# A change to a kernel

A Trainium2 kernel in raw Bass. Each change is traced through the code before it is run; then its result is given, and at the end why.

## The inputs

From the reference program:

~~~python
D_MODEL = 2048
BATCH = 1
SEQ = 1024
DEPTH = 1
HEAD_DIM = 64
MIX_WIDTH = D_MODEL
A_WIDTH = 3 * MIX_WIDTH // 8
A_HEADS = A_WIDTH // HEAD_DIM
DILATED_BRANCHES = ((128, 1), (512, 4), (2048, 16))
BAND_BLOCK = 128
B_WIDTH = MIX_WIDTH // 4
B_HEADS = B_WIDTH // HEAD_DIM
FOX_BLOCK = 128
C_VWIDTH = MIX_WIDTH - A_WIDTH - B_WIDTH
C_HEADS = 4
C_DV = C_VWIDTH // C_HEADS
C_DK = C_DV // 2
C_KWIDTH = C_HEADS * C_DK
GATE_RANK = 16
GATE_TEMP = 16.0
GLA_CHUNK = 64
RMS_EPS = 1e-6
IN_SPLITS = (A_WIDTH, A_WIDTH, A_WIDTH, A_WIDTH,
             B_WIDTH, B_WIDTH, B_WIDTH, B_WIDTH, B_HEADS,
             C_KWIDTH, C_KWIDTH, C_VWIDTH, C_VWIDTH, GATE_RANK)
IN_WIDTH = int(sum(IN_SPLITS))
SPLIT_IDX = [int(i) for i in np.cumsum(IN_SPLITS)[:-1]]
kernel_name = "hymba_style_dilated_fox_gla_hybrid"
_drawn_inputs = setup_inputs
def setup_inputs(seed: int = 0) -> dict:
    key = jax.random.key(seed)
    ks = jax.random.split(key, 13)
    nrm = jax.random.normal
    f32 = jnp.float32
    x = nrm(ks[0], (BATCH, SEQ, D_MODEL), f32)
    norm_g = 1.0 + 0.02 * nrm(ks[1], (DEPTH, D_MODEL), f32)
    w_in = nrm(ks[2], (DEPTH, D_MODEL, IN_WIDTH), f32) * D_MODEL ** -0.5
    a_q_gain = 1.0 + 0.02 * nrm(ks[3], (DEPTH, HEAD_DIM), f32)
    a_k_gain = 1.0 + 0.02 * nrm(ks[4], (DEPTH, HEAD_DIM), f32)
    b_q_gain = 1.0 + 0.02 * nrm(ks[5], (DEPTH, HEAD_DIM), f32)
    b_k_gain = 1.0 + 0.02 * nrm(ks[6], (DEPTH, HEAD_DIM), f32)
    fox_bias = (jnp.linspace(0.0, 6.0, B_HEADS, dtype=f32)[None, :]
                + 0.1 * nrm(ks[7], (DEPTH, B_HEADS), f32))
    gla_gate_up = nrm(ks[8], (DEPTH, GATE_RANK, C_KWIDTH), f32) * GATE_RANK ** -0.5
    gla_gate_bias = 0.1 * nrm(ks[9], (DEPTH, C_KWIDTH), f32)
    gla_out_gain = 1.0 + 0.02 * nrm(ks[10], (DEPTH, C_DV), f32)
    w_out = nrm(ks[11], (DEPTH, MIX_WIDTH, D_MODEL), f32) * MIX_WIDTH ** -0.5
    return {"x": x, "norm_g": norm_g, "w_in": w_in, "a_q_gain": a_q_gain,
            "a_k_gain": a_k_gain, "b_q_gain": b_q_gain, "b_k_gain": b_k_gain,
            "fox_bias": fox_bias, "gla_gate_up": gla_gate_up, "gla_gate_bias": gla_gate_bias,
            "gla_out_gain": gla_out_gain, "w_out": w_out}
def setup_inputs(seed=0):
    import zlib
    import numpy as np
    out = dict(_drawn_inputs(seed))
    spreads = {}
    factors = {'norm_g': 3.716,
     'a_q_gain': 8.0,
     'a_k_gain': 8.0,
     'b_q_gain': 8.0,
     'b_k_gain': 8.0,
     'gla_gate_bias': 3.785,
     'gla_out_gain': 8.0}
    for name, (base, spread) in spreads.items():
        noise = np.random.default_rng([zlib.crc32(name.encode()), seed]).standard_normal(out[name].shape)
        drawn = base * np.exp(spread * noise) if base else spread * noise
        out[name] = __import__('jax').numpy.asarray(drawn.astype(out[name].dtype))
    for name, factor in factors.items():
        out[name] = (out[name] * factor).astype(out[name].dtype)
    return out
~~~

## The kernel

This version passes the check below. Parts that the changes do not touch are left out, as marked.

~~~python
import concourse.bass as bass
from concourse import mybir
from contextlib import ExitStack
P = 128
SEQ = 1024
D_MODEL = 2048
KT = D_MODEL // P
NT = SEQ // P
HALF = 512
HEAD = 64
A_WIDTH = 768
B_WIDTH = 512
# ... lines 13 to 19 left out
A_PAIRS = A_WIDTH // P
B_PAIRS = B_WIDTH // P
# ... lines 22 to 32 left out
HALF_JOBS = 4
AHEAD = HALF_JOBS // 2
# ... lines 35 to 37 left out
PAIR_GROUPS = 4
# ... lines 39 to 44 left out
S_LOOP_B = S_B0 + PAIR_GROUPS
S_LAST_Z = S_LOOP_B + PAIR_GROUPS * (B_PAIRS - 1)
GROUPS = S_LAST_Z + 1
PAIRS = A_PAIRS + B_PAIRS
LAST = PAIRS - 1
Q_OUT = 4 * (GROUPS + AHEAD)
# ... lines 51 to 81 left out
MIX_SLOT = [4, 4, 5, 6, 6, 7, 8, 9, 9, 10, 10, 11, 12, 12, 13]
OUT_ORDER = list(range(LAST - 1)) + [LAST + 1, LAST + 2, LAST - 1] + list(range(LAST + 3, KT)) + [LAST]
KK_GATED = OUT_ORDER.index(LAST - 1)
MIX_LOADS = [k for k in range(0, KT, 2) if k != LAST - 1]
MIX_BUFS = 4
# ... lines 87 to 121 left out
def last_pair(pair):
    return isinstance(pair, int) and pair == LAST
# ... lines 124 to 127 left out
def build(nc, x, norm_g, w_in, a_q_gain, a_k_gain, b_q_gain, b_k_gain, fox_bias,
# ... lines 129 to 138 left out
    with ExitStack() as ctx:
# ... lines 140 to 152 left out
        act_hi = sb("act_hi", [P, KT, SEQ], F32R)
# ... lines 154 to 248 left out
        def mix_row(k):
            return vz[:] if k in (LAST - 1, LAST) else act_lo[:, k, :].bitcast(F32)
# ... lines 251 to 259 left out
        hi_done, lo_done, quarter_done, half_done, evac_done = (
            sem(n) for n in "hi_done lo_done quarter_done half_done evac_done".split())
        q_in, k_in, v_in, z_in, sq_done, sq_lo_done, ssq_done = (
            sem(n) for n in "q_in k_in v_in z_in sq_done sq_lo_done ssq_done ".split())
        normed, qh_done, ql_done, kh_done, k_other_done, kl_done, v_turned, vh_done = (
            sem(n) for n in "normed qh_done ql_done kh_done k_other_done kl_done v_turned vh_done".split())
# ... lines 266 to 269 left out
        pv_done, o_moved, o_summed, o_done, mixed_saved = (
            sem(n) for n in "pv_done o_moved o_summed o_done mixed_saved".split())
# ... lines 272 to 288 left out
        mix_hi, mix_lo, out_ready, out_summed, partial_ready, partial_summed = (
            sem(n) for n in "mix_hi mix_lo out_ready out_summed partial_ready partial_summed".split())
# ... lines 291 to 295 left out
        mix_in = [sem(f"mix_landed{i}") for i in range(MIX_BUFS)]
# ... lines 297 to 300 left out
        def _(sp):
            def load_quarter(s, kq, col):
                sp.wait_ge(lo_done, 4 * (s + AHEAD) + kq - 1)
# ... lines 304 to 357 left out
            with sp.Fori(AHEAD, C_ALONE) as s:
# ... lines 359 to 413 left out
            def load_gate(pair, row):
                saved(S_LAST_Z if last_pair(pair) else S_LOOP_A + PAIR_GROUPS * pair + 3)
                load_rows(vz[:], row, P, z_in)
            def load_q(pair, base, row):
                sp.wait_ge(qh_done, 2 * pair)
                sp.wait_ge(ql_done, 2 * pair)
                saved_of(pair, 0)
                load_rows(raw[:, 0, :], base + row, P, q_in)
            def load_k(pair, base, stride, row):
                sp.wait_ge(kh_done, 2 * pair)
                sp.wait_ge(k_other_done, 2 * pair)
                sp.wait_ge(kl_done, 2 * pair)
# ... lines 426 to 439 left out
            def store_pair(pair):
                sp.wait_ge(o_done, pair + 1)
# ... lines 442 to 466 left out
            def load_out_rows(n, kk, col):
                sp.wait_ge(lo_done, Q_OUT + n - 1)
                slot = (EARLY + kk) % 2 if not isinstance(n, int) else n % 2
                sp.dma_start(w_raw[:, slot, :], w_out_k[:, OUT_ORDER[kk], bass.ds(col, HALF)])\
# ... lines 471 to 494 left out
            def load_mixed(i):
                k = MIX_LOADS[i]
                if i >= MIX_BUFS:
                    sp.wait_ge(mix_hi, 2 * (i - MIX_BUFS) + 2)
                if k < 12:
                    sp.wait_ge(quarter_done, 3 * (S_LAST_Z + AHEAD) + k // 4 + 1)
                else:
                    sp.wait_ge(half_done, 2 * GROUPS)
                sp.dma_start(act_lo[:, k:k + 2, :].bitcast(F32), mixed[k * P:(k + 2) * P, :].rearrange("(k p) t -> p k t", p=P))\
                    .then_inc(mix_in[i % MIX_BUFS], 16)
# ... lines 505 to 512 left out
            for kq in range(3):
                load_quarter(S_LAST_Z, kq, last_column)
            load_gate(LAST - 1, last_column - P)
            sp.wait_ge(masked, ITEMS * LAST)
            load_bias(LAST, 1)
            load_quarter(S_LAST_Z, 3, last_column)
            sp.wait_ge(gla_saved, 16 * C_HEADS)
            sp.wait_ge(mixed_saved, 16 * (LAST - 1))
# ... lines 521 to 529 left out
            for n in range(2, EARLY):
                load_out_rows(n, n % (KT - 1), 0)
                if n == 6:
                    sp.wait_ge(mix_lo, KK_GATED + 1)
                    load_gate(LAST, last_column)
                if n == 7:
                    sp.wait_ge(silu_done, LAST)
# ... lines 537 to 585 left out
                sp.wait_ge(out_saved[t], 16 * (OUT_CG + 1))
        @block.gpsimd
        def _(pool):
            pool.memset(eps_col[:], EPS).then_inc(eps_ready, 1)
            pool.memset(ident[:], 0.0).then_inc(consts, 1)
            pool.memset(causal[:], 0.0).then_inc(consts, 1)
            pool.memset(half_ones[:], 0.0).then_inc(consts, 1)
            pool.memset(ws_st[:, :, :].bitcast(F32), 0.0).then_inc(ws_zeroed, 1)
            pool.wait_ge(consts, 3)
            pool.affine_select(out=ident[:], in_=ident[:], compare_op=ALU.not_equal, fill=1.0, base=0,
                                   pattern=[[-1, P]], channel_multiplier=1).then_inc(consts, 1)
            pool.affine_select(out=causal[:], in_=causal[:], compare_op=ALU.is_ge, fill=FAR, base=0,
                                   pattern=[[-1, P]], channel_multiplier=1).then_inc(consts, 1)
            pool.wait_ge(consts, 5)
            pool.memset(half_ones[0:HEAD, 0:HEAD], 1.0).then_inc(consts, 1)
            pool.wait_ge(consts, 6)
            pool.memset(half_ones[HEAD:P, HEAD:P], 1.0).then_inc(consts, 1)
            pool.wait_ge(consts, 7)
            pool.iota(dist_i[:], [[-1, SEQ]], base=(NT - 1) * P, channel_multiplier=1).then_inc(consts, 1)
            pool.wait_ge(x_turned, 4 * NT)
            pool.memset(gate_raw, 0.0).then_inc(gate_zeroed, 1)
            pool.wait_ge(c_done, 1)
            pool.wait_ge(small_saved, 16)
            pool.wait_ge(c_saved, 16)
            pool.wait_ge(gate_lows, 2)
            pool.wait_ge(gate_saved, 16)
            pool.memset(level_mask[:, :, :], 1.0).then_inc(levels_ready, 1)
            pool.wait_ge(levels_ready, 1)
            for l in range(LEVELS):
                b = 1 << l
                v = level_mask[:, l, :].rearrange("p (n r) -> p n r", r=b)
                pool.affine_select(out=v, in_=v, compare_op=ALU.is_ge, fill=0.0, base=0,
                                       pattern=[[-2 * b, HEAD // b], [0, b]], channel_multiplier=1)\
                                       .then_inc(levels_ready, 1)
            pool.wait_ge(levels_ready, 1 + LEVELS)
            for l in range(LEVELS):
                b = 1 << l
                v = level_mask[:, l, :].rearrange("p (n r) -> p n r", r=b)
                pool.affine_select(out=v, in_=v, compare_op=ALU.is_ge, fill=0.0, base=b - 1,
                                       pattern=[[2 * b, HEAD // b], [0, b]], channel_multiplier=-1)\
                                       .then_inc(levels_ready, 1)
            pool.memset(k_level[:, :, :], 0.0).then_inc(levels_ready, 1)
            pool.wait_ge(levels_ready, 2 + 2 * LEVELS)
            def gla_head(c):
                pool.wait_ge(gla_scaled, c + 1)
                pool.wait_ge(gla_k_in, 16 * (c + 1))
                for l in range(LEVELS):
                    b, n = 1 << l, LEVELS * c + l
                    pool.wait_ge(gla_lv, n - 1 if l >= 2 else LEVELS * c)
                    pool.wait_ge(gla_decay, n + 1)
                    pool.tensor_tensor(q_level[:, l % 2, :].rearrange("p (n r) -> p n r", r=b),
                                           blocks(g_q, b)[:, :, 1, :], blocks(g_t[:, l % 2, :], b)[:, :, 1, :],
                                           ALU.mult).then_inc(gla_ql, 1)
                    pool.tensor_tensor(blocks(k_level[:, l % 2, :], b)[:, :, 0, :], blocks(g_k, b)[:, :, 0, :],
                                           blocks(g_t[:, l % 2, :], b)[:, :, 0, :], ALU.mult).then_inc(gla_kl, 1)
                pool.wait_ge(gla_vt, 4 * (c + 1))
                pool.wait_ge(gla_eb, c + 1)
                pool.tensor_tensor(q_carry, g_q, g_t[:, 0, :], ALU.mult).then_inc(gla_qe, 1)
                pool.wait_ge(gla_le, c + 1)
                pool.tensor_tensor(k_carry, g_k, g_t[:, 1, :], ALU.mult).then_inc(gla_ke, 1)
                pool.wait_ge(gla_sigmoid, c + 1)
                pool.tensor_tensor(g_z[:, :, :], g_z[:, :, :], g_t[:, :, :], ALU.mult).then_inc(gla_silu, 1)
            gla_head(0)
            with pool.Fori(1, C_HEADS) as c:
                gla_head(c)
            def low_parts(pair, h):
                own, other = slice(h * HEAD, (h + 1) * HEAD), slice((1 - h) * HEAD, (2 - h) * HEAD)
                if not first_pair(pair):
                    pool.wait_ge(s_done, ITEMS * (pair - 1) + NT * (h + 1))
                pool.wait_ge(qh_done, 2 * pair + h + 1)
                pool.tensor_tensor(q_st[other, h, :], raw[own, 0, :], q_st[own, h, :].bitcast(F32),
                                   ALU.subtract).then_inc(ql_done, 1)
                pool.wait_ge(kh_done, 2 * pair + h + 1)
                pool.tensor_tensor(k_lo[own, h, :], raw[own, 1, :], k_hi[own, h, :].bitcast(F32),
                                   ALU.subtract).then_inc(kl_done, 1)
            pool.wait_ge(gla_out, 2 * C_HEADS)
            for h in range(2):
                pool.memset(k_lo[(1 - h) * HEAD:(2 - h) * HEAD, h, :].bitcast(F32), 0.0).then_inc(k_zeroed, 1)
            for h in range(2):
                low_parts(0, h)
# ... lines 666 to 671 stand in the diff
                slot = kq % 2
                if kq == 1:
                    act.wait_ge(half_done, 2 * s)
                if kq >= 2:
                    act.wait_ge(quarter_done, 3 * (s + AHEAD) + kq - 1)
                act.wait_ge(w_in_sem[slot], 16 * (2 * (s + AHEAD) + kq // 2 + 1))
                act.activation(w_hi[:, slot, :], w_raw[:, slot, :], ACT.Copy).then_inc(hi_done, 1)
            def split_hi_half(n, kq):
                slot = kq % 2
                if kq == 1 and n > 0:
                    act.wait_ge(half_done, n)
                if kq >= 2:
                    act.wait_ge(quarter_done, 3 * n + kq - 1)
                act.wait_ge(w_in_sem[slot], 16 * (2 * n + kq // 2 + 1))
                act.activation(w_hi[:, slot, :], w_raw[:, slot, :], ACT.Copy).then_inc(hi_done, 1)
            def split_hi_out(cg, kk):
                slot = (EARLY + kk) % 2
                if kk == 1:
                    if isinstance(cg, int) and cg == 1:
                        act.wait_ge(partial_ready, NT)
                    else:
                        act.wait_ge(out_ready, NT * (cg - 1))
                else:
                    act.wait_ge(quarter_done, 3 * (GROUPS + AHEAD) + EARLY - len(ROUNDS) + (KT - 1) * (cg - 1) + kk - 1 + (kk == 0))
                act.wait_ge(w_in_sem[slot], 16 * (2 * (GROUPS + AHEAD) + (KT // 2) * (cg - 1) + (EARLY + kk) // 2 + 1))
                act.activation(w_hi[:, slot, :], w_raw[:, slot, :], ACT.Copy).then_inc(hi_done, 1)
            def split_hi_early(n):
                r, kk = (n - 2) // (KT - 1), (n - 2) % (KT - 1)
                if n == 1:
                    act.wait_ge(half_done, 2 * GROUPS)
                elif kk == KT - 2:
                    act.wait_ge(partial_ready, ROUNDS[r][-1] + 1)
                else:
                    act.wait_ge(quarter_done, 3 * (GROUPS + AHEAD) + (KT - 2) * r + kk + 1)
                act.wait_ge(w_in_sem[n % 2], 16 * (2 * (GROUPS + AHEAD) + n // 2 + 1))
                act.activation(w_hi[:, n % 2, :], w_raw[:, n % 2, :], ACT.Copy).then_inc(hi_done, 1)
            def evac(s, th):
                act.wait_ge(half_done, 2 * s + th + 1)
                act.wait_ge(proj_saved[th], 16 * s)
                act.activation(stage[:, th, :], bank[th][:], ACT.Copy).then_inc(evac_done, 1)
            def save(s, row):
                for th in range(2):
                    act.wait_ge(evac_done, 2 * s + th + 1)
                    act.dma_start(proj[bass.ds(row, P), th * HALF:(th + 1) * HALF], stage[:, th, :])\
                        .then_inc(proj_saved[th], 16)
            def group(s, row, steps):
                for slot in range(8):
                    if slot % 2 == 0:
                        split_hi(s, slot // 2 + 1)
                    if slot == 7:
                        evac(s, 0)
                    steps(slot)
                evac(s, 1)
                save(s, row)
            act.add_instruction(mybir.InstLoadActFuncSet(name=nc.get_next_instruction_name(), act_func_set_id=LN_EXP_SET))
            act.wait_ge(eps_ready, 1)
            def row_scale(t):
                act.wait_ge(x_in[t % X_BUFS], 16 * (t // X_BUFS + 1))
                act.activation(junk[:], x_buf[t % X_BUFS], ACT.Square, accum_out=x_ssq[:, t:t + 1])\
                    .then_inc(x_squared, 1)
                act.wait_ge(x_squared, t + 1)
                act.activation(x_log[:, t:t + 1], x_ssq[:, t:t + 1], ACT.Ln, scale=1.0 / D_MODEL,
                               bias=eps_col[:]).then_inc(x_logged, 1)
                act.wait_ge(x_logged, t + 1)
                act.activation(x_rstd[:, t:t + 1], x_log[:, t:t + 1], ACT.Exp, scale=-0.5).then_inc(x_rooted, 1)
            def turned_hi(t):
                for b in range(4):
                    act.wait_ge(x_turned, 4 * t + b + 1)
                    act.activation(act_hi[:, 4 * b:4 * b + 4, t * P:(t + 1) * P],
                                   turn_banks[b].rearrange("p (k t) -> p k t", k=4), ACT.Copy).then_inc(x_hi_done, 1)
            def evac_half(n):
                act.wait_ge(half_done, n + 1)
                if n >= 2:
                    act.wait_ge(proj_saved[n % 2], 16 * (n // 2))
                act.activation(stage[:, n % 2, :], bank[n % 2][:], ACT.Copy).then_inc(evac_done, 1)
                act.wait_ge(evac_done, n + 1)
                act.dma_start(proj[COL_CQ + (n % 2) * P:COL_CQ + (n % 2 + 1) * P, (n // 2) * HALF:(n // 2 + 1) * HALF],
                              stage[:, n % 2, :]).then_inc(proj_saved[n % 2], 16)
            row_scale(0)
            for t in range(1, 4):
# ... lines 752 to 773 left out
            act.activation(ws_st[:, :, 0:SMALL], ws_raw[:, :, :], ACT.Copy).then_inc(ws_hi_done, 1)
# ... lines 775 to 778 left out
            act.activation(ident_r[:], ident[:], ACT.Copy).then_inc(rounded_consts, 1)
            act.activation(causal_r[:], causal[:], ACT.Copy).then_inc(rounded_consts, 1)
            act.activation(half_ones_r[:], half_ones[:], ACT.Copy).then_inc(rounded_consts, 1)
            act.wait_ge(small_done, 1)
            act.activation(small[:], scores[SMALL_LO:STACK, :], ACT.Copy).then_inc(small_moved, 1)
# ... lines 784 to 801 left out
            act.activation(gate_split.bitcast(F32R), gate_raw, ACT.Copy).then_inc(gate_rounded, 1)
            with act.Fori(AHEAD, C_ALONE) as s:
                group(s, COL_CQ + s * P, lambda slot: None)
            def gla_steps(c, slot):
# ... lines 806 to 819 left out
                if slot == G_TURN_V:
                    for i in range(4):
                        act.wait_ge(gla_vt, 4 * c + i + 1)
                        act.activation(v_rows[:, 2 * i:2 * i + 2, :],
                                       banks[2 + i][:, 0:2 * C_DV].rearrange("p (t v) -> p t v", t=2), ACT.Copy)\
# ... lines 825 to 830 left out
                if slot == G_TURN_K:
                    for i in range(2):
                        act.wait_ge(gla_kt, 2 * c + i + 1)
                        act.activation(k_rows[:, 4 * i:4 * i + 4, :],
                                       banks[6 + i][:, 0:4 * C_DK].rearrange("p (t d) -> p t d", t=4), ACT.Copy)\
# ... lines 836 to 843 left out
                if slot == G_OUT:
                    for i in range(4):
                        act.wait_ge(gla_o, 4 * c + i + 1)
                        act.activation(o_rows[:, 2 * i:2 * i + 2, :],
                                       banks[2 + i][:, 0:2 * C_DV].rearrange("p (t v) -> p t v", t=2), ACT.Copy)\
# ... lines 849 to 884 left out
                act.wait_ge(ssq_logged, 4 * pair + 2 * i + 2)
                act.activation(sq_wide, sq_wide, ACT.Exp, scale=-0.5).then_inc(root_done, 1)
            def stack(pair, h):
                own = slice(h * HEAD, (h + 1) * HEAD)
                if not first_pair(pair):
                    act.wait_ge(s_done, ITEMS * (pair - 1) + NT * (h + 1))
                act.wait_ge(normed, 2 * (pair + 1))
                act.activation(q_st[own, h, :], raw[own, 0, :], ACT.Copy).then_inc(qh_done, 1)
                act.activation(k_hi[own, h, :], raw[own, 1, :], ACT.Copy).then_inc(kh_done, 1)
            def values(pair, b):
                act.wait_ge(pv_done, ITEMS * pair)
                act.wait_ge(v_turned, 2 * pair + b + 1)
                act.activation(v_st[:, :, 4 * b:4 * b + 4, 0:HEAD],
                               side[:].rearrange("p (t h c) -> p h t c", t=4, h=2), ACT.Copy).then_inc(vh_done, 1)
            def gate(pair):
                to = last_gate[:] if last_pair(pair) else sq_wide
                act.wait_ge(z_bounded, pair + 1)
                act.activation(to, to, ACT.Exp, scale=-1.0).then_inc(gate_chain, 1)
                act.wait_ge(gate_chain, 2 * pair + 1)
                act.activation(to, to, ACT.Ln, bias=1.0).then_inc(gate_chain, 1)
                act.wait_ge(gate_chain, 2 * pair + 2)
                act.activation(to, to, ACT.Exp, scale=-1.0).then_inc(sigmoid_done, 1)
            def score(pair, j):
                n = (j % NT + 1) * P
                act.wait_ge(masked, ITEMS * pair + j + 1)
                act.activation(prob[:, j % 2, 0:n], prob[:, j % 2, 0:n], ACT.Exp, scale=-1.0, bias=neg_max[:, j:j + 1],
                                   accum_out=denom[:, j:j + 1]).then_inc(exp_done, 1)
            def turn(pair, j):
                n = (j % NT + 1) * P
                act.wait_ge(pv_done, ITEMS * pair + j)
                act.wait_ge(t_done, ITEMS * pair + j + 1)
                act.activation(pt_hi[:, 0:n], turned[:, 0:n], ACT.Copy).then_inc(pth_done, 1)
            def product(pair, j):
                if j % 4 == 3:
                    h, u = j // NT, j // 4
                    own, other = slice(h * HEAD, (h + 1) * HEAD), slice((1 - h) * HEAD, (2 - h) * HEAD)
                    cols = slice((u % 2) * HALF, (u % 2 + 1) * HALF)
                    if u == 0 and not first_pair(pair):
                        act.wait_ge(o_done, pair)
                    act.wait_ge(pv_done, ITEMS * pair + j + 1)
                    act.activation(o_full[own, cols], pv[other, :], ACT.Copy).then_inc(o_moved, 1)
            def steps_at(pair, slot, has_next=True):
                for name, j in steps_of(pair, slot):
                    if name == "values":
                        values(pair, j)
                    elif name == "product":
                        product(pair, j)
                    elif name == "turn":
                        turn(pair, j)
                    elif name == "score":
                        score(pair, j)
                    elif name == "stack1":
                        stack(pair, 1)
                    elif name == "gate" and not first_pair(pair):
                        gate(pair - 1)
                    elif name == "last gate":
                        gate(LAST)
                    elif name == "square" and has_next:
                        square(pair + 1, j)
                    elif name == "sum" and has_next:
                        log_sum(pair + 1, j)
                    elif name == "root" and has_next:
                        root(pair + 1, j)
                    elif name == "stack0" and has_next:
                        stack(pair + 1, 0)
            def first_steps(slot):
                for name, j in first_steps_of(slot):
                    if name == "sum":
                        log_sum(0, j)
                    elif name == "root":
                        root(0, j)
                    elif name == "square":
                        square(0, j)
                    elif name == "stack0":
                        stack(0, 0)
            group(S_FIRST_V, 2 * A_WIDTH, first_steps)
            def pair_body(pair, s0, columns):
                for g in range(PAIR_GROUPS):
                    group(s0 + g, columns[g], lambda slot, g=g: steps_at(pair, 8 * g + slot))
                steps_at(pair, SLOTS)
# ... lines 965 to 973 stand in the diff
            def last_pair_slot(slot, steps):
                ahead = [n + 1 for n in early_at(slot)]
                for n in ahead[:1]:
                    split_next(n)
                steps()
                for n in ahead[1:]:
                    split_next(n)
            def split_next(n):
                if n < EARLY:
# ... lines 983 to 999 stand in the diff
            pair_body(A_PAIRS - 1, S_B0, columns_of(COL_B, B_WIDTH, 0, 0, A_WIDTH, (A_PAIRS - 1) * P))
            with act.Fori(0, B_PAIRS - 1) as p:
                pair_body(A_PAIRS + p, S_LOOP_B + 4 * p, columns_of(COL_B, B_WIDTH, (p + 1) * P, COL_B, B_WIDTH, p * P))
# ... lines 1003 to 1010 stand in the diff
        @block.vector
        def _(dve):
            def split_lo(s, kq):
                slot = kq % 2
                dve.wait_ge(hi_done, 4 * (s + AHEAD) + kq + 1)
                dve.tensor_tensor(w_lo[:, slot, :], w_raw[:, slot, :], w_hi[:, slot, :].bitcast(F32), ALU.subtract)\
                    .then_inc(lo_done, 1)
            def group(s, steps):
                for slot in range(8):
                    if slot % 2 == 0:
                        split_lo(s, slot // 2 + 1)
                    steps(slot)
            def split_lo_half(n, kq):
                dve.wait_ge(hi_done, 4 * n + kq + 1)
                dve.tensor_tensor(w_lo[:, kq % 2, :], w_raw[:, kq % 2, :], w_hi[:, kq % 2, :].bitcast(F32), ALU.subtract)\
                    .then_inc(lo_done, 1)
            def normalize(t):
                if t == 0:
                    dve.wait_ge(g_in, 16)
                dve.wait_ge(x_rooted, t + 1)
                x_t = x_buf[t % X_BUFS]
                dve.scalar_tensor_tensor(out=x_t, in0=x_t, scalar=x_rstd[:, t:t + 1], in1=g_wide[:], op0=ALU.mult,
                                         op1=ALU.mult).then_inc(x_normed, 1)
            def turned_lo(t):
                for b in range(4):
                    dve.wait_ge(x_hi_done, 4 * t + b + 1)
                    at = (slice(None), slice(4 * b, 4 * b + 4), slice(t * P, (t + 1) * P))
                    dve.tensor_tensor(act_lo[at], turn_banks[b].rearrange("p (k t) -> p k t", k=4),
                                      act_hi[at].bitcast(F32), ALU.subtract).then_inc(x_lo_done, 1)
            normalize(0)
            for t in range(1, 4):
                normalize(t)
                turned_lo(t - 1)
            split_lo_half(0, 0)
            turned_lo(3)
            split_lo_half(0, 1)
            normalize(4)
            split_lo_half(0, 2)
            normalize(5)
            turned_lo(4)
            split_lo_half(0, 3)
            split_lo_half(0, 4)
            normalize(6)
            turned_lo(5)
            split_lo_half(1, 1)
            split_lo_half(1, 2)
            normalize(7)
            turned_lo(6)
            split_lo_half(1, 3)
            split_lo_half(1, 4)
            dve.wait_ge(ws_hi_done, 1)
            dve.tensor_tensor(ws_st[:, :, SMALL_LO:STACK], ws_raw[:, :, :], ws_st[:, :, 0:SMALL].bitcast(F32),
                              ALU.subtract).then_inc(ws_lo_done, 1)
            turned_lo(7)
            split_lo_half(2, 1)
            step = [0]
            def link(ins):
                step[0] += 1
                ins.then_inc(dist_chain, 1)
                dve.wait_ge(dist_chain, step[0])
            dve.wait_ge(consts, 8)
            link(dve.tensor_copy(dist[:], dist_i[:]))
            link(dve.tensor_scalar(mod_i[:], dist_i[:], 3, None, ALU.bitwise_and))
            link(dve.tensor_copy(term[:], mod_i[:]))
            link(dve.tensor_scalar(term[:], term[:], 0.0, None, ALU.is_equal))
            link(dve.scalar_tensor_tensor(out=count[:], in0=dist[:], scalar=512.0, in1=term[:], op0=ALU.is_le, op1=ALU.mult))
            link(dve.scalar_tensor_tensor(out=count[:], in0=dist[:], scalar=128.0, in1=count[:], op0=ALU.is_le, op1=ALU.add))
            link(dve.tensor_scalar(mod_i[:], dist_i[:], 15, None, ALU.bitwise_and))
            link(dve.tensor_copy(term[:], mod_i[:]))
            link(dve.tensor_scalar(term[:], term[:], 0.0, None, ALU.is_equal))
            link(dve.tensor_tensor(count[:], count[:], term[:], ALU.add))
            link(dve.scalar_tensor_tensor(out=count[:], in0=dist[:], scalar=0.0, in1=count[:], op0=ALU.is_ge, op1=ALU.mult))
            link(dve.tensor_scalar(term[:], count[:], 0.5, FAR, ALU.is_lt, ALU.mult))
            link(dve.tensor_scalar(dist[:], count[:], 1.5, -LN2, ALU.is_ge, ALU.mult))
            link(dve.tensor_tensor(term[:], term[:], dist[:], ALU.add))
            link(dve.tensor_scalar(dist[:], count[:], 2.5, LN2 - LN3, ALU.is_ge, ALU.mult))
            link(dve.tensor_tensor(logit_bias[:, 1, :], term[:], dist[:], ALU.add))
            dve.wait_ge(gains_in, 16 * 11)
            for n in (0, 2):
                link(dve.tensor_scalar(gains[:, n:n + 1], gains[:, n:n + 1], -float(HEAD) ** -0.5, None, ALU.mult))
# ... lines 1091 to 1114 left out
            with dve.Fori(AHEAD, C_ALONE) as s:
# ... lines 1116 to 1240 left out
            def gated(pair, rows, cols, halves):
                dve.wait_ge(silu_done, pair + 1)
                dve.wait_ge(o_summed, 4 * pair + halves)
                dve.tensor_tensor(vz[rows, cols], o_full[rows, cols], vz[rows, cols], ALU.mult).then_inc(o_done, 1)
# ... lines 1245 to 1279 left out
            def steps_at(pair, kind, slot, next_kind):
                for name, j in steps_of(pair, slot):
                    if name == "values":
                        values(pair, j)
                    elif name == "product":
                        product(pair, j)
                    elif name == "turn":
                        turn(pair, j)
                    elif name == "scale":
                        scale(pair, j)
                    elif name == "score":
                        score(pair, j, kind)
                    elif name == "stack1":
                        stack(pair, 1)
                    elif name == "bound" and not first_pair(pair):
                        bound(pair - 1)
                    elif name == "silu" and not first_pair(pair):
                        silu(pair - 1)
                    elif name == "gated" and not first_pair(pair):
                        gated(pair - 1, slice(0, P), slice(0, SEQ), 4)
                    elif name == "last bound":
                        bound(LAST)
                    elif name == "last silu":
                        silu(LAST)
                        gated(LAST, slice(0, HEAD), slice(0, SEQ), 2)
                    elif name == "root" and next_kind is not None:
                        norm(pair + 1, j, next_kind)
                    elif name == "square" and next_kind is not None:
                        square(pair + 1, j)
                    elif name == "stack0" and next_kind is not None:
                        stack(pair + 1, 0)
            def first_steps(slot):
                for name, j in first_steps_of(slot):
                    if name == "root":
                        norm(0, j, 0)
                    elif name == "square":
                        square(0, j)
                    elif name == "stack0":
# ... lines 1318 to 1323 left out
            def last_body():
                def steps(slot):
                    steps_at(LAST, 1, slot, None)
                    for kk in range(KT - 1):
                        if MIX_SLOT[kk] == slot:
                            mix_lo_part(kk)
                group(S_LAST_Z, steps)
# ... lines 1331 to 1354 left out
            def mix_lo_part(kk):
                dve.wait_ge(mix_hi, kk + 1)
                k = OUT_ORDER[kk]
                dve.tensor_tensor(act_lo[:, k, :], mix_row(k), act_hi[:, k, :].bitcast(F32), ALU.subtract)\
# ... lines 1359 to 1389 left out
        def _(pe):
            def half_quarter(s, kq, th):
                if th == 0:
                    pe.wait_ge(lo_done, 4 * (s + AHEAD) + kq + 1)
# ... lines 1394 to 1398 left out
                elif th == 1:
                    mm.then_inc(quarter_done, 1)
            def quarter(acc, kq, th):
                at = slice(th * HALF, (th + 1) * HALF)
                for k in range(4):
                    hi, lo = (w[:, kq % 2, k * P:(k + 1) * P] for w in (w_hi, w_lo))
                    xh, xl = (a[:, 4 * kq + k, at] for a in (act_hi, act_lo))
# ... lines 1406 to 1410 left out
            def half_job(n, kq):
# ... lines 1412 to 1416 left out
                quarter(bank[n % 2][:], kq, n // 2).then_inc(half_done if kq == 3 else quarter_done, 1)
# ... lines 1418 to 1422 left out
            def small_columns(th):
# ... lines 1424 to 1426 left out
                for k in range(KT):
                    pe.matmul(scores[0:STACK, at], ws_st[:, k, :], act_hi[:, k, at], start=(k == 0), stop=False)
# ... lines 1429 to 1455 left out
            with pe.Fori(AHEAD, C_ALONE) as s:
# ... lines 1457 to 1553 left out
            def score(pair, j, kind):
                h, i = j // NT, j % NT
                n = (i + 1) * P
                if i == 0:
                    pe.wait_ge(ql_done, 2 * pair + h + 1)
                    pe.wait_ge(kl_done, 2 * pair + h + 1)
# ... lines 1560 to 1592 left out
            def steps_at(pair, kind, slot, has_next):
                for name, j in steps_of(pair, slot):
                    if name == "values":
                        values(pair, j)
                    elif name == "product":
                        product(pair, j)
                    elif name == "turn":
                        turn(pair, j)
                    elif name == "score":
                        score(pair, j, kind)
                    elif name == "sum" and has_next:
# ... lines 1604 to 1608 left out
            def last_body():
                group(S_LAST_Z, lambda slot: steps_at(LAST, 1, slot, False))
                for slot in range(8, SLOTS + 1):
                    steps_at(LAST, 1, slot, False)
                    for n in early_at(slot):
                        early_quarter(n)
            def early_quarter(n):
                r, kk = n // (KT - 1), n % (KT - 1)
                k = OUT_ORDER[kk]
                pe.wait_ge(lo_done, Q_OUT + n + 1)
                pe.wait_ge(mix_lo, kk + 1)
                for i, t in enumerate(ROUNDS[r]):
                    if kk == 0:
                        pe.wait_ge(evac_done, 2 * GROUPS)
                        pe.wait_ge(vl_done, 2 * PAIRS)
                        if r > 0:
                            pe.wait_ge(partial_summed, ROUNDS[r - 1][i] + 1)
                    hi, lo = (a[:, k, t * P:(t + 1) * P] for a in (act_hi, act_lo))
# ... lines 1627 to 1631 left out
                if kk < KT - 2:
                    mm.then_inc(quarter_done, 1)
# ... lines 1634 to 1645 left out
            def out_quarter(cg, kk, only=False):
                at_end = kk == KT - 1
                slot = EARLY % 2 if only else (EARLY + kk) % 2
                k = OUT_ORDER[kk]
# ... lines 1650 to 1652 left out
                for t in range(NT):
                    if kk == 0 and isinstance(cg, int):
                        pe.wait_ge(o_summed, 4 * PAIRS)
                        pe.wait_ge(partial_summed, NT)
                    elif kk == 0 or only:
                        pe.wait_ge(out_summed, NT * (cg - 2) + t + 1)
                    hi, lo = (a[:, k, t * P:(t + 1) * P] for a in (act_hi, act_lo))
# ... lines 1660 to 1664 left out
                if not at_end:
                    mm.then_inc(quarter_done, 1)
# ... lines 1667 to 1689 left out
~~~

## The check

Each version is built for the chip and then run in the instruction-level simulator with its race detector on. The run must end, and the outputs must be finite and agree with the reference within bounds. A version can fail by a data race, a semaphore race, a deadlock, NaN or inf, wrong values, a read of memory that it has not written, or a refusal by the build. The simulator fills memory that was never written with NaN and refuses most reads of bytes that still belong to an earlier tile.

## Change 1, to the kernel above

~~~diff
--- before.py
+++ after.py
@@ -666,6 +666,21 @@
             with pool.Fori(1, A_PAIRS + B_PAIRS) as p:
                 for h in range(2):
                     low_parts(p, h)
+            def mix_hi_part(kk):
+                k = OUT_ORDER[kk]
+                if k == LAST - 1:
+                    pool.wait_ge(o_done, LAST)
+                    pool.wait_ge(quarter_done, 3 * (S_LAST_Z + AHEAD) + k // 4 + 1)
+                elif k == LAST:
+                    pool.wait_ge(o_done, LAST + 3)
+                else:
+                    i = MIX_LOADS.index(k // 2 * 2)
+                    pool.wait_ge(mix_in[i % MIX_BUFS], 16 * (i // MIX_BUFS + 1))
+                pool.tensor_copy(act_hi[:, k, :], mix_row(k)).then_inc(mix_hi, 1)
+            pool.wait_ge(ql_done, 2 * PAIRS)
+            pool.wait_ge(kl_done, 2 * PAIRS)
+            for kk in range(KT):
+                mix_hi_part(kk)
         @block.scalar
         def _(act):
             def split_hi(s, kq):
@@ -965,9 +980,6 @@
             def last_body():
                 def steps(slot):
                     steps_at(LAST, slot, False)
-                    for kk in range(KT - 1):
-                        if MIX_SLOT[kk] == slot:
-                            mix_hi_part(kk)
                 group(S_LAST_Z, COL_B + 3 * B_WIDTH + (B_PAIRS - 1) * P, steps)
                 for slot in range(8, SLOTS + 1):
                     last_pair_slot(slot, lambda: steps(slot))
@@ -983,17 +995,6 @@
                     split_hi_early(n)
                 else:
                     split_hi_out(1, 0)
-            def mix_hi_part(kk):
-                k = OUT_ORDER[kk]
-                if k == LAST - 1:
-                    act.wait_ge(o_done, LAST)
-                    act.wait_ge(quarter_done, 3 * (S_LAST_Z + AHEAD) + k // 4 + 1)
-                elif k == LAST:
-                    act.wait_ge(o_done, LAST + 3)
-                else:
-                    i = MIX_LOADS.index(k // 2 * 2)
-                    act.wait_ge(mix_in[i % MIX_BUFS], 16 * (i // MIX_BUFS + 1))
-                act.activation(act_hi[:, k, :], mix_row(k), ACT.Copy).then_inc(mix_hi, 1)
             pair_body(0, S_LOOP_A, columns_of(0, A_WIDTH, P, 0, A_WIDTH, 0))
             with act.Fori(1, A_PAIRS - 1) as p:
                 pair_body(p, S_LOOP_A + 4 * p, columns_of(0, A_WIDTH, (p + 1) * P, 0, A_WIDTH, p * P))
@@ -1003,8 +1004,6 @@
             last_body()
             for kk in range(KT):
                 split_hi_out(*((1, kk + 1) if kk < KT - 1 else (2, 0)))
-                if kk == 2:
-                    mix_hi_part(KT - 1)
             with act.Fori(2, OUT_CG) as cg:
                 for kk in range(KT):
                     split_hi_out(*((cg, kk + 1) if kk < KT - 1 else (cg + 1, 0)))
~~~

### Trace

1. The hunks in order.
 - Hunk 1 (gpsimd): after the `low_parts` loop, adds `mix_hi_part`, waits on `ql_done` and `kl_done` at `2 * PAIRS`, and 16 `tensor_copy` from `mix_row(k)` (`vz` or `act_lo`) into `act_hi[:, k, :]`, each incrementing `mix_hi`.
 - Hunk 2 (scalar, `last_body`): removes 15 calls placed by `MIX_SLOT`.
 - Hunk 3: removes the scalar definition and its waits on `o_done`, `quarter_done` and `mix_in`.
 - Hunk 4: removes the call for `KT - 1` after `split_hi_out` at `kk == 2`.
 No buffer, bank, shape or DMA changes.

2. Constants. `A_PAIRS` = 6, `B_PAIRS` = 4, `PAIRS` = 10, `LAST` = 9. `OUT_ORDER` = 0..7, 10, 11, 8, 12..15, 9, so `KK_GATED` = 10 and there are 16 entries. `MIX_LOADS` = 0, 2, 4, 6, 10, 12, 14. The non-gated k values 0..7 and 10..15 all find their pair in it. k = 8 and 9 take the first two branches, so `index` never fails.

3. Legality. `mix_row(k)` is `vz[:]` or `act_lo[:, k, :].bitcast(F32)`, and the output is the F32R tile `act_hi`. Are these operands reachable? All are in SBUF, and the Trainium skill's GPSIMD page bars that engine from PSUM only and lists `tensor_copy` among its operations. The other engines' view of hi is the F32R-typed tile, written with its own dtype, so the product is still a rounded hi. The lo part is computed from the stored hi, `mix_row(k) - act_hi`, so a different rounding would still be compensated within what F32R keeps.

4. Write after read on `act_hi`. PE reads row k in the last projection group, `quarter(acc, kq, th)` with row `4 * kq + k`.
 - k = 0: `load_mixed(0)` waits `quarter_done >= 3 * (S_LAST_Z + AHEAD) + 1`, then increments `mix_in[0]`; the pool waits 16 on it.
 - k = 10: i = 4, `mix_in[0]`, wait 32. The load waits the quarter count + 3.
 - k = 12 and up: the load waits `half_done >= 2 * GROUPS`.
 - k = 8: the pool itself waits `quarter_done` at + 3.
 - k = 9: `o_done >= 12` is a DVE count. The same pool queue has already waited + 3 at k = 8, which covers rows 8..11.
 The removed scalar waits are all present in the pool copy, so each overwrite is still behind PE's reads.

5. `mix_in` reuse. Load 4 raises the same semaphore as load 0. It waits `mix_hi >= 2`, which the pool reaches only after its waits of 16 for k = 0 and 1. Load 5 waits 4 and load 6 waits 6, each behind the matching waits. There is one incrementer of `mix_hi` and it runs in order of kk. Could a Pool increment arrive early? Completion requires all eight cores and writes drained, so a count of kk + 1 means that copy has landed. Consecutive copies write different rows and read nothing the previous one wrote, so the Pool core-skew warning does not bite.

6. Read side. DVE `mix_lo_part(kk)` waits `mix_hi >= kk + 1`, then overwrites `act_lo[:, k, :]` in place, so the pool's read is finished. PE's `early_quarter` waits `mix_lo >= kk + 1`, which carries hi too. The corresponding wait of `out_quarter` is in left-out lines, but it would name the same semaphores, whose values keep their meaning.

7. `vz`. For kk = 10 the pool waits `o_done >= 9`: nine `gated` calls, pairs 0..8. The next writer is `load_gate(LAST, last_column)` behind `mix_lo >= KK_GATED + 1` = 11, and that count needs `mix_hi >= 11`, so it follows the pool's read. For kk = 15 the wait is 12. The first of the last pair's `gated` calls is printed (to 10) and the others are left out; the threshold is unchanged from the removed line.

8. The pool queue itself. Do `ql_done >= 20` and `kl_done >= 20` get met? `low_parts` adds one each per pair and h: 2 from pair 0, 18 from the loop over 1..9. Both reach exactly 20 from earlier instructions of this queue. `low_parts` writes `q_st` and `k_lo`, unrelated to the copies.

9. New ordering that could close a cycle. Mixing now starts only after `low_parts(9, 1)`, which needs `s_done >= ITEMS * 8 + 2 * NT` and `qh_done`, `kh_done` at 20. Those come from scalar's "stack1" of the last pair. DVE meets `mix_lo_part(0)` and `(1)` at slot 4 and blocks there until `mix_hi` is 2. If stack1 lay at a much later slot, scalar's earlier `score` steps would need `masked` values DVE could not yet produce, and everything would stop. Scalar no longer blocks at slot 4, so it can run to stack1 as far as DVE's slot 0 to 4 output allows. The slot is set by `steps_of`, which is left out. What the printed lines show is that stack1's own waits, previous pair's scores and `normed >= 20`, are satisfied at the start of the pair. `load_q` of a following pair also waits for both stacks, which favours an early slot. No cycle is shown, but this stays the open point.

10. Other cycles. Pool kk = 10 waits `gated(8)` on DVE. DVE's own mix part 10 is at slot 11, and before it DVE needs only `mix_hi` up to 10, all from loads that do not depend on `gated(8)`. DVE's order of `gated(8)` before slot 11 was already needed for the old scalar wait. Pool kk = 11..14 need loads 5 and 6, which wait `mix_hi` 4 and 6, and `half_done`; neither needs a later pool copy. Pool kk = 15 is last, so blocking on `o_done >= 12` holds nothing else on that queue, and no pool instruction printed follows it.

11. Did scalar's presence in the chain protect something? PE's early accumulation reuses PSUM. `early_quarter` at kk = 0 has explicit waits `evac_done >= 2 * GROUPS` and `vl_done >= 2 * PAIRS`, so bank reuse does not lean on `mix_hi`. The generic pair steps run without any `mix_hi` wait in the other nine pairs, and scalar's weight splits have their own `quarter_done`, `partial_ready` and `w_in_sem` waits. Buffers of the left-out output sums cannot be checked.

12. Weighing. The moved copies carry every wait, the counts agree, and operands are in SBUF. The riskiest new access is the pool write of `act_hi[:, k, :]` against PE's last projection reads, closed by `sp.wait_ge(quarter_done, 3 * (S_LAST_Z + AHEAD) + k // 4 + 1)` before the load and by the pool's `mix_in` wait. The remaining risk is a deadlock from a late stack1 slot. The forecast is a pass.

Verdict before the run: it passes the check (chance of passing: 78 in 100).

### Result

The version passed the check. It also gave the right result on a Trainium2 chip.

## Why change 1 passed

A near version failed with a data race:

~~~text
RaceCondition: Serialization hazard (Pool instruction with Q7 core 0 reading SBUF partitions 64-79 then Pool instruction with Q7 core 4 reading SBUF partitions 64-79): the earlier instruction is Pool instruction #142 and engine Pool is only synchronized with Pool instructions through #140 when the current instruction issues; two Q7 cores both reading, or both writing, the same 16 SBUF partitions at the same time can corrupt data and hang the Pool engine (seen on trn2 hardware). Make the Pool engine wait for the earlier instruction's completion before it issues the current one.
Earlier instruction:
[cut]
~~~

From that version to this one:

~~~diff
--- before.py
+++ after.py
@@ -678,4 +678,6 @@
                     pool.wait_ge(mix_in[i % MIX_BUFS], 16 * (i // MIX_BUFS + 1))
                 pool.tensor_copy(act_hi[:, k, :], mix_row(k)).then_inc(mix_hi, 1)
+            pool.wait_ge(ql_done, 2 * PAIRS)
+            pool.wait_ge(kl_done, 2 * PAIRS)
             for kk in range(KT):
                 mix_hi_part(kk)
~~~

The rule comes from the message: two Pool instructions in which different Q7 cores read, or both write, the same 16 partitions must be ordered by a completion wait. Cores count from the operand's start partition. In `low_parts` with h = 1, `raw[own, 1, :]` and `k_hi[own, h, :]` start at partition 64, so core 0 reads 64-79. The new `pool.tensor_copy(act_hi[:, k, :], mix_row(k))` starts at 0, so core 4 reads 64-79. The buffers differ; the partitions do not. The GPSIMD page adds that consecutive Pool instructions are no barrier between cores.

The near version lacked the two waits and failed on exactly this pattern: core 0, then core 4, on partitions 64-79, with Pool instruction #142 earlier and synchronization only through #140. #142 is likely one of the last `low_parts` subtractions; the printed part does not name the pair.

`pool.wait_ge(ql_done, 2 * PAIRS)` and `pool.wait_ge(kl_done, 2 * PAIRS)` make Pool wait for count 20 on each, so every subtraction has completed before the first copy. Before the change the copies ran on the scalar engine, and no full-width Pool instruction followed `low_parts`. Its own 64-row operands start at 0 or 64, so core 0 takes 64-79 each time. The copies all start at 0 and share one map. Dropping only one of the waits was not run.

The trace in hindsight. The forecast was right. The waits and counts of steps 4, 5 and 7 close the data ordering, but the decisive risk was missed. Step 8 is false where it says `low_parts` writes are "unrelated to the copies": both instructions use partitions 64-79 through different cores, core 0 and core 4, and the two added waits are what separates them. Step 5 tested the core-skew warning only between copies. Step 10 is false in "mix part 10 is at slot 11": `MIX_SLOT[10]` is 10. The open doubt of step 9, a late "stack1" slot closing a cycle, rested on the left-out `steps_of`; the run ended, which settles it. Step 11 left the output sums unchecked, and the check passed.

To carry over. When full-width work is added to the Pool queue behind Pool instructions whose operands start at another partition, map each operand's cores from its own start partition and look for a completion wait between them, even where the buffers differ.
